# Transformer block with dilated attention, top-k indexed attention and gated MLP

A Trainium2 kernel in Tile, and a series of changes to it. Each change is traced through the code, then its result is given.

The kernel computes one block over 512 tokens, with each float32 matmul split into F32R high and low parts and run as two or three matmuls accumulated in PSUM. After projections and indexer scores, `attn_step` runs 36 steps over eight head pairs: scores, softmax, transposes one step later, and a finished head's `values` a further step later. Projection work waits in `queue` as parts, which `fill` and `drain` place between attention steps. `tc.manual_schedule` keeps the PE in code order until `pe_order.close()`, while Tile orders the other engines by dependencies, priorities and free slots. The attention pools `wp` and `ap` close before `wp2` and `fp` open for the output projection and the MLP, and `const`, `kp` and `small` stay open throughout.

## The inputs

The reference program's inputs, by name, type and shape:

~~~text
x: float32 [1, 512, 1024]
norm_mix: float32 [1, 1024]
w_in: float32 [1, 1024, 4808]
w_up_a: float32 [1, 512, 1024]
w_up_b: float32 [1, 512, 1024]
w_out: float32 [1, 1024, 1024]
norm_ffn: float32 [1, 1024]
w_gate: float32 [1, 1024, 2816]
w_up: float32 [1, 1024, 2816]
w_down: float32 [1, 2816, 1024]
norm_final: float32 [1024]
~~~

## The kernel

This version passes the check below.

~~~python
import math
from contextlib import ExitStack, contextmanager
import numpy as np
import concourse.bass as bass
import concourse.tile as tile
from concourse import mybir
from concourse._compat import with_exitstack
from concourse.masks import make_identity
F32 = mybir.dt.float32
F32R = mybir.dt.float32r
AF = mybir.ActivationFunctionType
ALU = mybir.AluOpType
P = 128
T = 512
D = 1024
KT = D // P
NB = T // P
HD = 64
NH = 8
DFF = 2816
NF = DFF // P
D_IN = 4808
TOPK = 128
EPS = 1e-6
NEG = -1.0e30
LOWEST = -3.0e38
ATTN_SCALE = HD ** -0.5
IDX_SCALE = (64 ** -0.5) * (8 ** -0.5)
QA, KA, VA, QB, KB, VB, QI, KI, WI, GA, GB = (
    0, 512, 1024, 1536, 2048, 2112, 2176, 2688, 2752, 2760, 3784)
@with_exitstack
def hybrid_block(ctx: ExitStack, tc: tile.TileContext, x, norm_mix, w_in, w_up_a, w_up_b, w_out,
                 norm_ffn, w_gate, w_up, w_down, norm_final, c_rope, c_ropeT, c_mask, out):
    nc = tc.nc
    x2 = x.rearrange("b t d -> (b t) d")
    out2 = out.rearrange("b t d -> (b t) d")
    win, wua, wub, wo = w_in[0], w_up_a[0], w_up_b[0], w_out[0]
    wg, wu, wd = w_gate[0], w_up[0], w_down[0]
    const = ctx.enter_context(tc.tile_pool(name="const", bufs=1))
    kp = ctx.enter_context(tc.tile_pool(name="kp", bufs=1))
    small = ctx.enter_context(tc.tile_pool(name="small", bufs=4))
    at_stack = ExitStack()
    wp = at_stack.enter_context(tc.tile_pool(name="wp", bufs=1))
    ap = at_stack.enter_context(tc.tile_pool(name="ap", bufs=1))
    levels = {}
    @contextmanager
    def level(n):
        saved = tc.cur_priority
        tc.cur_priority = levels.get(n, 1000000 * n)
        try:
            yield
        finally:
            levels[n] = tc.cur_priority
            tc.cur_priority = saved
    def k2(dt=F32, name="k2"):
        return kp.tile([P, 512], dt, tag="k2", bufs=K2, name=name)
    K2 = 41
    RAW, WB = 5, 8
    RAW2, WB2 = 5, 8
    NFP = 12
    TKL = 4
    VAB = 3
    LOWB = 1
    PRE = 3
    RT1, RT2, RT3 = 1, 0, 0
    PLO = [(0, 1)]
    PLOA = (1, 0, 1, 1)
    YB = 4
    DOTF = 1.5
    ident = const.tile([P, P], F32, name="ident")
    make_identity(nc, ident)
    warm = const.tile([P, 1], F32, name="warm")
    nc.scalar.activation(warm, ident[:, 0:1], AF.Sqrt)
    xs = []
    tc.cur_priority = 1000000
    def load_x(b):
        halves = []
        for h in range(2):
            t = k2(name=f"x_{b}_{h}")
            nc.sync.dma_start(t, x2[b * P:(b + 1) * P, h * 512:(h + 1) * 512])
            halves.append(t)
        return halves
    WMAX = 512
    cnt = [0]
    def chunk(src, cols, kts=KT, per=2, pool_lo=None):
        res = []
        n = sum(c for _, c in cols)
        sv = src.rearrange("(k p) c -> p k c", p=P)
        for k0 in range(0, kts, per):
            a = min(per, kts - k0)
            raw = wp.tile([P, WMAX], F32, tag="raw", bufs=RAW, name="raw")[:, :a * n].rearrange("p (a c) -> p a c", a=a)
            o = 0
            for c0, cn in cols:
                nc.sync.dma_start(raw[:, :, o:o + cn], sv[:, k0:k0 + a, c0:c0 + cn])
                o += cn
            hi = wp.tile([P, WMAX], F32R, tag="whi", bufs=WB, name="whi")[:, :a * n].rearrange("p (a c) -> p a c", a=a)
            lo = wp.tile([P, WMAX], F32R, tag="wlo", bufs=WB, name="wlo")[:, :a * n].rearrange("p (a c) -> p a c", a=a)
            nc.scalar.activation(hi, raw, AF.Copy)
            cnt[0] += 1
            who = pool_lo or PLO[0]
            eng = nc.gpsimd if who[cnt[0] % len(who)] else nc.vector
            eng.tensor_tensor(lo, raw, hi.bitcast(F32), op=ALU.subtract)
            for j in range(a):
                res.append((hi[:, j], lo[:, j]))
        return res
    def mm3(o, l, r, start, stop):
        nc.tensor.matmul(o, l[0], r[0], start=start, stop=False)
        nc.tensor.matmul(o, l[0], r[1], start=False, stop=False)
        nc.tensor.matmul(o, l[1], r[0], start=False, stop=stop)
    ps_stack = ExitStack()
    ps = ps_stack.enter_context(tc.tile_pool(name="ps", bufs=1, space=bass.MemoryType.PSUM))
    def acc(name="acc"):
        return ps.tile([P, 512], F32, tag="acc", bufs=3, name=name)
    def trp(name="tr"):
        return ps.tile([P, 512], F32, tag="tr", bufs=2, name=name)
    def sps(name="s"):
        return ps.tile([P, 512], F32, tag="s", bufs=3, name=name)
    gs = const.tile([16, P], F32, name="gs")
    nc.sync.dma_start(gs[0:8, :], norm_mix.rearrange("o (k p) -> (o k) p", p=P))
    nc.sync.dma_start(gs[8:16, :], norm_ffn.rearrange("o (k p) -> (o k) p", p=P))
    xs.append(load_x(0))
    W_I1 = chunk(win, [(QI, 256)], pool_lo=(0,))
    for b in range(1, NB):
        xs.append(load_x(b))
    rope = k2(name="rope").rearrange("p (b s d) -> p b s d", b=NB, s=2)
    nc.sync.dma_start(rope, c_rope)
    ropeT = ap.tile([P, 2, 512], F32, name="ropeT")
    nc.sync.dma_start(ropeT, c_ropeT)
    gp = trp("gp")
    nc.tensor.transpose(gp[:, :16], gs, ident[:16, :16])
    gT = const.tile([P, 16], F32, name="gT")
    nc.vector.tensor_copy(gT, gp[:, :16])
    def rstd_of(ss, n, name, r=None):
        v = small.tile([P, n], F32, tag="rstd_v", name=f"{name}_v")
        nc.vector.tensor_scalar(v, ss, 1.0 / D, EPS, op0=ALU.mult, op1=ALU.add)
        s = small.tile([P, n], F32, tag="rstd_s", name=f"{name}_s")
        nc.scalar.activation(s, v, AF.Sqrt)
        r = const.tile([P, n], F32, name=f"{name}_r") if r is None else r
        nc.vector.reciprocal(s, s)
        t = small.tile([P, n], F32, tag="rstd_t", name=f"{name}_t")
        for i in range(2):
            if n == 1:
                nc.vector.scalar_tensor_tensor(t, s, v, s, op0=ALU.mult, op1=ALU.mult)
            else:
                nc.vector.tensor_tensor(t, s, s, op=ALU.mult)
                nc.vector.tensor_tensor(t, t, v, op=ALU.mult)
            nc.vector.tensor_scalar(t, t, -0.5, 1.5, op0=ALU.mult, op1=ALU.add)
            nc.vector.tensor_tensor(r if i else s, s, t, op=ALU.mult)
        return r
    def row_bcast(r, name, alloc, pool=None):
        p_ = alloc("rb")
        for b in range(NB):
            nc.tensor.transpose(p_[:, b * P:(b + 1) * P], r[:, b:b + 1].to_broadcast([P, P]), ident)
        t = pool.tile([P, 512], F32, name=name) if pool else k2(name=name)
        nc.vector.tensor_copy(t, p_)
        return t
    hT = [(k2(F32R, f"hTh{k}"), k2(F32R, f"hTl{k}")) for k in range(KT)]
    rs1 = const.tile([P, NB], F32, name="rs1")
    def load_hT(b):
        with level(0):
            turn_x(b)
        ssh = small.tile([P, 2], F32, name="ssh")
        for h in range(2):
            jk = ap.tile([P, 512], F32, tag="sm", bufs=4, name="junk")
            nc.scalar.activation(jk, xs[b][h], AF.Square, accum_out=ssh[:, h:h + 1])
        ss = small.tile([P, 1], F32, name="ss1")
        nc.vector.tensor_tensor(ss, ssh[:, 0:1], ssh[:, 1:2], op=ALU.add)
        rstd_of(ss, 1, f"rs1{b}", rs1[:, b:b + 1])
    def turn_x(b):
        for kk in range(0, KT, 4):
            p_ = (trp if b % 2 else sps)("xT")
            for j in range(4):
                k = kk + j
                nc.tensor.transpose(p_[:, j * P:(j + 1) * P], xs[b][k // 4][:, (k % 4) * P:(k % 4 + 1) * P], ident)
            for j in range(4):
                k = kk + j
                hi, lo = hT[k]
                nc.scalar.activation(hi[:, b * P:(b + 1) * P], p_[:, j * P:(j + 1) * P], AF.Copy, scale=gT[:, k:k + 1])
                nc.vector.scalar_tensor_tensor(lo[:, b * P:(b + 1) * P], p_[:, j * P:(j + 1) * P], gT[:, k:k + 1],
                                               hi[:, b * P:(b + 1) * P].bitcast(F32), op0=ALU.mult, op1=ALU.subtract)
    queue = []
    debt = [0.0]
    def fill(us):
        debt[0] += us
        with level(3):
            while queue and debt[0] > 0:
                cost, part = queue.pop(0)
                part()
                debt[0] -= cost
        if not queue:
            debt[0] = min(debt[0], 0.0)
    def drain(until=0):
        with level(3):
            while len(queue) > until:
                queue.pop(0)[1]()
        debt[0] = 0.0
    def proj_parts(get_w, n, b, done, alloc=None):
        p_ = []
        def part(k0):
            if k0 == 0:
                p_.append(acc("proj"))
            W = get_w()
            for k in range(k0, k0 + 4):
                hi, lo = hT[k]
                mm3(p_[0][:, :n], (hi[:, b * P:(b + 1) * P], lo[:, b * P:(b + 1) * P]), W[k], k == 0, k == KT - 1)
            if k0 + 4 == KT:
                done(p_[0])
        return [(12 * n / 2400, lambda k0=k0: part(k0)) for k0 in (0, 4)]
    def lazily(make):
        got = []
        def get():
            if not got:
                got.append(make())
            return got[0]
        return get
    def rope_to(z, src, nh, b):
        r = rs1[:, b:b + 1]
        s3 = src.rearrange("p (h d) -> p h d", d=HD)
        if nh <= 4:
            t1 = k2(name="t1")
            t1, t2 = t1[:, :nh * HD], t1[:, 256:256 + nh * HD]
        else:
            t1, t2 = k2(name="t1")[:, :nh * HD], k2(name="t2")[:, :nh * HD]
        t13 = t1.rearrange("p (h d) -> p h d", d=HD)
        t23 = t2.rearrange("p (h d) -> p h d", d=HD)
        C = rope[:, b, 0, :].unsqueeze(1).to_broadcast([P, nh, HD])
        Sn = rope[:, b, 1, 0:32].unsqueeze(1).to_broadcast([P, nh, 32])
        Sp = rope[:, b, 1, 32:64].unsqueeze(1).to_broadcast([P, nh, 32])
        nc.vector.scalar_tensor_tensor(t13, s3, r, C, op0=ALU.mult, op1=ALU.mult)
        nc.vector.scalar_tensor_tensor(t23[:, :, 0:32], s3[:, :, 32:64], r, Sn, op0=ALU.mult, op1=ALU.mult)
        nc.vector.scalar_tensor_tensor(t23[:, :, 32:64], s3[:, :, 0:32], r, Sp, op0=ALU.mult, op1=ALU.mult)
        nc.gpsimd.tensor_tensor(z, t1, t2, op=ALU.add)
    HALF = [slice(0, 64), slice(64, 128)]
    HALF = [slice(0, 64), slice(64, 128)]
    def queries(z, name):
        q = [k2(F32R, f"{name}{h}") for h in range(2)]
        for h, (r, o) in enumerate((HALF, HALF[::-1])):
            nc.scalar.activation(q[h][r, :], z[r, :], AF.Copy)
            nc.vector.tensor_tensor(q[h][o, :], z[r, :], q[h][r, :].bitcast(F32), op=ALU.subtract)
        return q
    def key_pair(z, name):
        hi, lo = k2(F32R, name + "h"), k2(F32R, name + "l")
        nc.scalar.activation(hi, z, AF.Copy)
        nc.vector.tensor_tensor(lo, z, hi.bitcast(F32), op=ALU.subtract)
        return (hi, hi), lo
    def keys(z, name, heads=(0, 1)):
        hi, lo = [None, None], k2(F32R, name + "l")
        for h in heads:
            r = HALF[h]
            hi[h] = k2(F32R, f"{name}{h}")
            nc.scalar.activation(hi[h][r, :], z[r, :], AF.Copy)
            nc.scalar.activation(hi[h][HALF[1 - h], :], z[r, :], AF.Copy)
            nc.vector.tensor_tensor(lo[r, :], z[r, :], hi[h][r, :].bitcast(F32), op=ALU.subtract)
        return hi, lo
    def heads_T(zs, slot, name):
        p_ = acc(name)
        for b in range(NB):
            nc.tensor.transpose(p_[:, b * P:(b + 1) * P], zs[b][:, slot * P:(slot + 1) * P], ident)
        return p_
    def slot_parts(get_w, m, done):
        p_ = []
        def part(k0):
            if k0 == 0:
                p_.append(acc("slot"))
            W = get_w()
            for k in range(k0, k0 + 2):
                mm3(p_[0], (W[k][0][:, m * P:(m + 1) * P], W[k][1][:, m * P:(m + 1) * P]), hT[k], k == 0, k == KT - 1)
            if k0 + 2 == KT:
                done(p_[0])
        return [(6 * 512 / 2400, lambda k0=k0: part(k0)) for k0 in range(0, KT, 2)]
    def rope_T(p_):
        raw, sw, z = k2(name="raw"), k2(name="sw"), k2(name="z")
        nc.scalar.activation(raw, p_, AF.Copy)
        for i in range(4):
            o = i ^ 1
            nc.scalar.dma_start(sw[32 * i:32 * i + 32, :], raw[32 * o:32 * o + 32, :])
        (nc.vector if RT1 else nc.gpsimd).tensor_tensor(z, raw, ropeT[:, 0, :], op=ALU.mult)
        (nc.vector if RT2 else nc.gpsimd).tensor_tensor(sw, sw, ropeT[:, 1, :], op=ALU.mult)
        (nc.vector if RT3 else nc.gpsimd).tensor_tensor(z, z, sw, op=ALU.add)
        return z
    def idx_parts(get_w1, res, tiles):
        zs = lazily(lambda: [k2(name=f"z1_{b}") for b in range(2)] + [k2(name=f"z2_{b}") for b in range(NB)])
        z1 = lambda b: zs()[b // 2][:, (b % 2) * 256:(b % 2 + 1) * 256]
        z2 = lambda b: zs()[2 + b][:, :384]
        get_w2 = lazily(lambda: chunk(win, [(QI + 256, 328)], per=1))
        def done1(p_, b):
            rope_to(z1(b), p_[:, :256], 4, b)
        def done2(p_, b):
            rope_to(z2(b)[:, :320], p_[:, :320], 5, b)
            nc.gpsimd.tensor_copy(z2(b)[:, 320:384], z2(b)[:, 256:320])
            nc.vector.tensor_scalar(tiles[:, b, :], p_[:, 320:328], rs1[:, b:b + 1], IDX_SCALE, op0=ALU.mult, op1=ALU.mult)
        first = [proj_parts(get_w1, 256, b, lambda p_, b=b: done1(p_, b)) for b in range(NB)]
        second = [proj_parts(get_w2, 328, b, lambda p_, b=b: done2(p_, b)) for b in range(NB)]
        def turn(i, z, slot):
            return [(0.43, lambda: res.__setitem__(i, (queries if i else key_pair)(heads_T([z(b) for b in range(NB)], slot, f"idx{i}"), f"idx{i}")))]
        return (first, second, [turn(1, z1, 0), turn(2, z1, 1)], [turn(0, z2, 2), turn(3, z2, 0), turn(4, z2, 1)])
    def mqa_parts(res):
        ws = [lazily(lambda c=c: chunk(win, [(QB + 256 * c, 256)])) for c in range(2)] + [lazily(lambda: chunk(win, [(KB, 128)], per=4))]
        def done_q(i, p_):
            res[1 + i] = queries(rope_T(p_), f"qB{i}")
        def done_kv(p_):
            z = k2(name="kv")
            nc.scalar.activation(z, p_, AF.Copy)
            sw = k2(name="sw")
            for i in range(2):
                nc.scalar.dma_start(sw[32 * i:32 * i + 32, :], z[32 - 32 * i:64 - 32 * i, :])
            kz = k2(name="z")
            r = HALF[0]
            nc.vector.tensor_tensor(kz[r, :], z[r, :], ropeT[r, 0, :], op=ALU.mult)
            nc.vector.tensor_tensor(sw[r, :], sw[r, :], ropeT[r, 1, :], op=ALU.mult)
            nc.vector.tensor_tensor(kz[r, :], kz[r, :], sw[r, :], op=ALU.add)
            hi, lo = k2(F32R, "kBh"), k2(F32R, "kBl")
            for o in HALF:
                nc.scalar.activation(hi[o, :], kz[r, :], AF.Copy)
            for o in HALF:
                nc.vector.tensor_tensor(lo[o, :], kz[r, :], hi[r, :].bitcast(F32), op=ALU.subtract)
            res[0] = (hi, hi), lo
            kv.append(z)
        def turn_v():
            t_ = acc("vT")
            for b in range(NB):
                nc.tensor.transpose(t_[:, b * HD:(b + 1) * HD], kv[0][HALF[1], b * P:(b + 1) * P], ident[HALF[1], HALF[1]])
            v = vb()
            for b in range(NB):
                src = t_[:, b * HD:(b + 1) * HD]
                nc.scalar.activation(v[:, b, 0:64], src, AF.Copy, scale=rs1[:, b:b + 1])
                nc.vector.scalar_tensor_tensor(v[:, b, 64:128], src, rs1[:, b:b + 1],
                                               v[:, b, 0:64].bitcast(F32), op0=ALU.mult, op1=ALU.subtract)
        kv = []
        return ([slot_parts(ws[2], 0, done_kv)] +
                [slot_parts(ws[i // 2], i % 2, lambda p_, i=i: done_q(i, p_)) for i in range(4)], [(0.43, turn_v)])
    va = {}
    def va_parts(c):
        get_w = lazily(lambda: chunk(win, [(VA + 256 * c, 256)]))
        def done(p_, b):
            for pr in (2 * c, 2 * c + 1):
                if b == 0:
                    va[pr] = ap.tile([P, NB, 2, P], F32R, tag="va", bufs=VAB, name=f"va{pr}")
                src = p_[:, pr % 2 * P:(pr % 2 + 1) * P].rearrange("p (s d) -> p s d", s=2)
                vh, vl = va[pr][:, b, :, 0:64], va[pr][:, b, :, 64:128]
                nc.scalar.activation(vh, src, AF.Copy, scale=rs1[:, b:b + 1])
                nc.vector.scalar_tensor_tensor(vl, src, rs1[:, b:b + 1], vh.bitcast(F32), op0=ALU.mult, op1=ALU.subtract)
        return [proj_parts(get_w, 256, b, lambda p_, b=b: done(p_, b)) for b in range(NB)]
    qkA = {}
    def qka_parts(pr):
        get_w = lazily(lambda: chunk(win, [(QA + P * pr, P), (KA + P * pr, P)]))
        qkA[pr] = {}
        def done(m, p_):
            qkA[pr][m] = (keys if m else queries)(rope_T(p_), f"qk{m}A{pr}")
        return [slot_parts(get_w, m, lambda p_, m=m: done(m, p_)) for m in range(2)]
    def gate_parts(base, c, store):
        get_w = lazily(lambda: chunk(win, [(base + c * 256, 256)]))
        def part(m, k0, p_):
            if k0 == 0:
                p_.append(acc("gate"))
            W = get_w()
            for k in range(k0, k0 + 2):
                l = (W[k][0][:, m * P:(m + 1) * P], W[k][1][:, m * P:(m + 1) * P])
                mm3(p_[0], l, hT[k], k == 0, k == KT - 1)
            if k0 + 2 == KT:
                t = k2(name="gate")
                nc.vector.tensor_tensor(t, p_[0], rb1[0], op=ALU.mult)
                nc.scalar.activation(t, t, AF.Tanh, scale=0.5)
                store.append(t)
        res = []
        for m in range(2):
            p_ = []
            res.append([(6 * 512 / 2400, lambda m=m, k0=k0, p_=p_: part(m, k0, p_)) for k0 in range(0, KT, 2)])
        return res
    def flat(*lists):
        return [x for l in lists for x in l]
    def qk(o, q, k, half, b, w):
        r = HALF[half]
        qs = slice(b * P, (b + 1) * P)
        return [(o[:, :w], q[half][:, qs], k[0][half][:, :w]), (o[:, :w], q[half][r, qs], k[1][r, :w])]
    def qk_units(units, name):
        tiles = [sps(name) for _ in units]
        mms = [qk(t, q, k, half, b, (b + 1) * P) for t, (q, k, half, b) in zip(tiles, units)]
        for i in range(2):
            for m in mms:
                nc.tensor.matmul(*m[i], start=i == 0, stop=i == 1)
        return tiles
    zero = const.tile([P, P], F32, name="zero")
    nc.gpsimd.memset(zero, 0.0)
    maskb = {0: const.tile([P, P], F32, name="maskb0")}
    nc.gpsimd.affine_select(out=maskb[0], in_=zero, compare_op=ALU.is_ge, fill=NEG, base=0,
                            pattern=[[-1, P]], channel_multiplier=1)
    top, cur = {}, {}
    def topk_rounds(r0, r1):
        for r in range(r0, r1):
            for b in (3, 2, 1):
                w = (b + 1) * P
                src = score[b] if r == 0 else cur[b]
                nc.vector.max(top[b][:, 8 * r:8 * r + 8], src[:, :w])
            if r < TOPK // 8 - 1:
                for b in (3, 2, 1):
                    w = (b + 1) * P
                    src = score[b] if r == 0 else cur[b]
                    nc.vector.match_replace(cur[b][:, :w], top[b][:, 8 * r:8 * r + 8], src[:, :w], LOWEST)
    def topk_mask(b):
        w = (b + 1) * P
        thr = top[b][:, TOPK - 1:TOPK]
        need = small.tile([P, 1], F32, name="need")
        e0 = ap.tile([P, TOPK], F32, tag="e0", bufs=1, name="e0")
        nc.vector.tensor_scalar(e0, top[b], thr, None, op0=ALU.is_equal, op1=ALU.add, accum_out=need)
        eq = ap.tile([P, 512], F32, tag="eq", bufs=1, name="eq")[:, :w]
        nc.vector.tensor_scalar(eq, score[b][:, :w], thr, None, op0=ALU.is_equal)
        cs = cur[b][:, :w]
        nc.vector.tensor_tensor_scan(cs, eq, eq, 0.0, op0=ALU.add, op1=ALU.bypass)
        nc.vector.scalar_tensor_tensor(eq, cs, need, eq, op0=ALU.is_le, op1=ALU.mult)
        nc.vector.scalar_tensor_tensor(eq, score[b][:, :w], thr, eq, op0=ALU.is_gt, op1=ALU.add)
        nc.vector.tensor_scalar(score[b][:, :w], eq, 1.0, -NEG, op0=ALU.subtract, op1=ALU.mult)
        maskb[b] = score[b]
    PTW = 3 * 384 + 512
    def pt_view(t, j0, n, c0, c):
        v = bass.AP(tensor=t.tensor, offset=t.offset + j0 * 384 + c0, ap=[t.ap[0], [384, n], [1, c]])
        return v
    class Head:
        def __init__(self, q, k, half, mask, v, store):
            self.q, self.k, self.half, self.mask, self.v, self.store = q, k, half, mask, v, store
            self.ph = self.pl = None
        def softmax(self, p_, b):
            w = (b + 1) * P
            sm = ap.tile([P, 512], F32, tag="sm", bufs=4, name="sm")[:, :w]
            st = small.tile([P, 3], F32, name="st", bufs=8)
            nc.vector.tensor_tensor_reduce(sm, p_[:, :w], self.mask(b), -ATTN_SCALE, 3.0e38, ALU.add, ALU.min, st[:, 0:1])
            nc.scalar.activation(sm, sm, AF.Exp, bias=st[:, 0:1], scale=-1.0, accum_out=st[:, 1:2])
            nc.vector.reciprocal(st[:, 2:3], st[:, 1:2])
            nc.gpsimd.tensor_scalar(sm, sm, st[:, 2:3], 1.0, op0=ALU.mult, op1=ALU.mult)
            return sm
        def turn(self, sm, b):
            if self.ph is None:
                self.ph = ap.tile([P, PTW], F32R, tag="pth", bufs=2, name="pth")
                self.pl = ap.tile([P, PTW], F32R, tag="ptl", bufs=2, name="ptl")
            t_ = trp("pT")
            for j in range(b + 1):
                nc.tensor.transpose(t_[:, j * P:(j + 1) * P], sm[:, j * P:(j + 1) * P], ident)
            oh = pt_view(self.ph, 0, b + 1, b * P, P)
            ol = pt_view(self.pl, 0, b + 1, b * P, P)
            t3 = t_[:, :(b + 1) * P].rearrange("p (j c) -> p j c", c=P)
            nc.scalar.activation(oh, t3, AF.Copy)
            nc.vector.tensor_tensor(ol, t3, oh.bitcast(F32), op=ALU.subtract)
        def values(self):
            y = sps("y")
            for j in range(NB):
                ph, pl = (t[:, j * 512:j * 384 + 512] for t in (self.ph, self.pl))
                v = self.v(j)
                if j == NB - 1:
                    nc.tensor.matmul(y[0:64, j * P:], v[:, 0:64], pl, start=False, stop=False)
                nc.tensor.matmul(y[:, j * P:], v, ph, start=j == 0, stop=j == NB - 1)
                if j < NB - 1:
                    nc.tensor.matmul(y[0:64, j * P:], v[:, 0:64], pl, start=False, stop=False)
            low = ap.tile([64, 512], F32, tag="low", bufs=LOWB, name="low")
            nc.scalar.activation(low, y[64:128, :], AF.Copy)
            nc.vector.tensor_tensor(self.store(), y[0:64, :], low, op=ALU.add)
    heads = {}
    turning, ready = [], []
    def attn_step(t, make, us):
        units = []
        for half, u in ((0, t), (1, t - 2)):
            if 0 <= u < 32:
                if u % 4 == 0:
                    heads[half] = make(u // 4, half)
                units.append((heads[half], 3 - u % 4))
        with level(2):
            if units:
                tiles = qk_units([(h.q, h.k, h.half, b) for h, b in units], "sc")
            for h in ready:
                h.values()
            ready.clear()
            new = [(h, h.softmax(p_, b), b) for (h, b), p_ in zip(units, tiles)] if units else []
            for h, sm, b in turning:
                h.turn(sm, b)
                if b == 0:
                    ready.append(h)
            turning[:] = new
        fill(us)
    def split(y):
        yh, yl = k2(F32R, "yh"), k2(F32R, "yl")
        nc.scalar.activation(yh, y, AF.Copy)
        nc.vector.tensor_tensor(yl, y, yh.bitcast(F32), op=ALU.subtract)
        return yh, yl
    yA, yB = {}, {}
    mA, mB, mT = [], [], []
    vb = lazily(lambda: ap.tile([P, NB, P], F32R, name="vb"))
    def head_of(pr, half):
        rows = HALF[half]
        def store():
            if half == 0:
                if pr < 4:
                    yA[pr] = kp.tile([P, 512], F32, tag="y", bufs=YB, name=f"A{pr}y")
                else:
                    yB[pr - 4] = ap.tile([P, 512], F32, tag="eq" if pr == 7 else "cur", bufs=1 if pr == 7 else 3, name=f"B{pr}y")
            return (yA[pr] if pr < 4 else yB[pr - 4])[rows, :]
        if pr < 4:
            q, k = qkA[pr][0], qkA[pr][1]
            return Head(q, k, half, lambda b: lc[:, (3 - b) * P:], lambda j: va[pr][:, j, half], store)
        return Head(bT[pr - 3], bT[0], half, lambda b: maskb[b][:, :(b + 1) * P], lambda j: vb()[:, j], store)
    pe_order = ExitStack()
    pe_order.enter_context(tc.manual_schedule(engines={mybir.EngineType.PE}))
    wis = const.tile([P, NB, 8], F32, name="wis")
    idxT, bT = {}, {}
    first, second, turn1, turn2 = idx_parts(lambda: W_I1, idxT, wis)
    V0, P0 = va_parts(0), qka_parts(0)
    load_hT(0)
    load_hT(1)
    queue += first[0]
    drain()
    load_hT(2)
    queue += first[1]
    drain()
    load_hT(3)
    queue += flat(first[2], first[3], second[0], turn1[0], second[1], turn1[1], second[2], second[3], V0[0], turn2[0], V0[1], turn2[1], turn2[2])
    drain()
    rb1 = [row_bcast(rs1, "rb1", acc)]
    for i in range(2):
        nc.gpsimd.tensor_tensor(ropeT[:, i, :], ropeT[:, i, :], rb1[0], op=ALU.mult)
    lc = ap.tile([P, 512], F32, name="lc")
    nc.sync.dma_start(lc, c_mask)
    queue += flat(V0[2], V0[3], *P0)
    score = {}
    for b in (3, 2, 1):
        w = (b + 1) * P
        score[b] = sc = ap.tile([P, 512], F32, tag="score", bufs=3, name=f"score{b}")
        for hp in range(4):
            for s, p_ in enumerate(qk_units([(idxT[1 + hp], idxT[0], s, b) for s in range(2)], "dots")):
                h = 2 * hp + s
                rl = ap.tile([P, 512], F32, tag="sm", bufs=4, name="relu")
                nc.scalar.activation(rl[:, :w], p_[:, :w], AF.Relu)
                if h == 0:
                    nc.vector.tensor_scalar(sc[:, :w], rl[:, :w], wis[:, b, h:h + 1], None, op0=ALU.mult)
                else:
                    nc.vector.scalar_tensor_tensor(sc[:, :w], rl[:, :w], wis[:, b, h:h + 1], sc[:, :w], op0=ALU.mult, op1=ALU.add)
            fill(DOTF)
        nc.gpsimd.affine_select(out=sc[:, b * P:w], in_=sc[:, b * P:w], compare_op=ALU.is_ge, fill=LOWEST, base=0,
                                pattern=[[-1, P]], channel_multiplier=1)
    drain()
    for b in (3, 2, 1):
        top[b] = const.tile([P, TOPK], F32, name=f"top{b}")
        cur[b] = ap.tile([P, 512], F32, tag="cur", bufs=3, name=f"cur{b}")
    with level(TKL):
        topk_rounds(0, TOPK // 8)
        for b in (3, 2, 1):
            topk_mask(b)
    PLO[0] = PLOA
    P1, P2, P3 = [qka_parts(pr) for pr in (1, 2, 3)]
    V1 = va_parts(1)
    B, TV = mqa_parts(bT)
    G = [gate_parts(base, c, store) for base, store in ((GA, mA), (GB, mB)) for c in range(4)]
    queue += flat(*P1, *P2, *P3, *V1, *B, TV)
    for g in G:
        queue += flat(*g)
    total = len(queue)
    until = {t: total - queue.index(part) - 1 for t, part in ((3, P1[1][-1]), (7, P2[1][-1]), (11, P3[1][-1]), (15, TV[0]))}
    until[16] = until[15]
    drain(total - queue.index(P1[0][PRE]) - 1)
    costs = sum(c for c, _ in queue[:len(queue) - until[16]])
    qa = costs / 16
    qb = sum(c for c, _ in queue[len(queue) - until[16]:]) / 18
    for t in range(36):
        if t in until and len(queue) > until[t]:
            drain(until[t])
        attn_step(t, head_of, qa if t < 16 else qb)
    with level(2):
        for h in ready:
            h.values()
    drain()
    pe_order.close()
    def up_tile(W, y, m, p_):
        for k in range(4):
            l = (W[k][0][:, m * P:(m + 1) * P], W[k][1][:, m * P:(m + 1) * P])
            mm3(p_, l, y[k], k == 0, k == 3)
        return p_
    at_stack.close()
    ps_stack.close()
    tc.cur_priority = 8000000
    ps2 = ctx.enter_context(tc.tile_pool(name="ps2", bufs=8, space=bass.MemoryType.PSUM))
    wp = ctx.enter_context(tc.tile_pool(name="wp2", bufs=1))
    fp = ctx.enter_context(tc.tile_pool(name="fp", bufs=1))
    RAW, WB = RAW2, WB2
    def acc(name="o"):
        return ps2.tile([P, 512], F32, tag="o", bufs=7, name=name)
    def acc8(name):
        return ps2.tile([P, 512], F32, tag="o8", bufs=1, name=name)
    PLO[0] = (0, 1)
    x1 = [load_x(b) for b in range(NB)]
    yA = [split(yA[i]) for i in range(4)]
    for c in range(4):
        U = chunk(wua, [(c * 256, 256)], kts=4)
        for j in range(2):
            t = mA[2 * c + j]
            u_ = up_tile(U, yA, j, acc("up"))
            nc.vector.scalar_tensor_tensor(t, t, 1.0, u_, op0=ALU.add, op1=ALU.mult)
    yB = [split(yB[i]) for i in range(4)]
    for c in range(4):
        U = chunk(wub, [(c * 256, 256)], kts=4)
        for j in range(2):
            m = 2 * c + j
            t, t2 = mA[m], mB[m]
            u_ = up_tile(U, yB, j, acc("up"))
            nc.vector.scalar_tensor_tensor(t2, t2, 1.0, u_, op0=ALU.add, op1=ALU.mult)
            nc.vector.tensor_tensor(t, t, t2, op=ALU.add)
            hi, lo = k2(F32R, f"mh{m}"), k2(F32R, f"ml{m}")
            nc.scalar.activation(hi, t, AF.Copy)
            nc.vector.tensor_tensor(lo, t, hi.bitcast(F32), op=ALU.subtract)
            mT.append((hi, lo))
    ssh2 = const.tile([P, NB, 2], F32, name="ssh2")
    h2 = []
    for h in range(2):
        W = chunk(wo, [(512 * h, 512)], per=1)
        po = [acc("x1") for b in range(NB)]
        for k in range(KT):
            for b in range(NB):
                mm3(po[b], (mT[k][0][:, b * P:(b + 1) * P], mT[k][1][:, b * P:(b + 1) * P]), W[k], k == 0, k == KT - 1)
        for b in range(NB):
            nc.vector.scalar_tensor_tensor(x1[b][h], po[b], 0.5, x1[b][h], op0=ALU.mult, op1=ALU.add)
        for k in range(4 * h, 4 * h + 4):
            t_ = acc("x1T")
            for b in range(NB):
                nc.tensor.transpose(t_[:, b * P:(b + 1) * P], x1[b][h][:, (k % 4) * P:(k % 4 + 1) * P], ident)
            hi, lo = k2(F32R, f"h2h{k}"), k2(F32R, f"h2l{k}")
            nc.scalar.activation(hi, t_, AF.Copy, scale=gT[:, 8 + k:9 + k])
            nc.vector.scalar_tensor_tensor(lo, t_, gT[:, 8 + k:9 + k], hi.bitcast(F32), op0=ALU.mult, op1=ALU.subtract)
            h2.append((hi, lo))
        for b in range(NB):
            jk = k2(name="junk")
            nc.scalar.activation(jk, x1[b][h], AF.Square, accum_out=ssh2[:, b, h:h + 1])
    ss2 = const.tile([P, NB], F32, name="ss2")
    nc.vector.tensor_tensor(ss2, ssh2[:, :, 0], ssh2[:, :, 1], op=ALU.add)
    rs2 = rstd_of(ss2, NB, "rs2")
    rb2 = row_bcast(rs2, "rb2", acc8, fp)
    gF = fp.tile([P, D], F32, name="gF")
    actT = []
    for f in range(0, NF, 2):
        G = []
        W = chunk(wg, [(f * P, 256)])
        for j in range(2):
            p_ = acc("g")
            for k in range(KT):
                mm3(p_, (W[k][0][:, j * P:(j + 1) * P], W[k][1][:, j * P:(j + 1) * P]), h2[k], k == 0, k == KT - 1)
            g = fp.tile([P, 512], F32, tag="g", bufs=3, name="g")
            nc.vector.tensor_tensor(g, p_, rb2, op=ALU.mult)
            nc.scalar.activation(g, g, AF.Silu)
            G.append(g)
        W = chunk(wu, [(f * P, 256)])
        for j in range(2):
            p_ = acc("u")
            for k in range(KT):
                mm3(p_, (W[k][0][:, j * P:(j + 1) * P], W[k][1][:, j * P:(j + 1) * P]), h2[k], k == 0, k == KT - 1)
            u = fp.tile([P, 512], F32, tag="u", bufs=2, name="u")
            nc.vector.tensor_tensor(u, p_, rb2, op=ALU.mult)
            nc.vector.tensor_tensor(u, u, G[j], op=ALU.mult)
            if f < NFP:
                hi, lo = fp.tile([P, 512], F32R, name=f"ah{f + j}"), fp.tile([P, 512], F32R, name=f"al{f + j}")
            else:
                hi, lo = [(kp.tile([P, 512], F32R, tag="y", bufs=YB, name=f"a{n}{f + j}") if f + j >= NF - 4 else k2(F32R, f"a{n}{f + j}")) for n in "hl"]
            nc.scalar.activation(hi, u, AF.Copy)
            nc.vector.tensor_tensor(lo, u, hi.bitcast(F32), op=ALU.subtract)
            actT.append((hi, lo))
    nc.sync.dma_start(gF, bass.AP(tensor=norm_final.tensor, offset=norm_final.offset, ap=[[0, P], [1, D]]))
    po = {(b, h): (acc8 if (b, h) == (0, 0) else acc)(f"o{b}{h}") for b in range(NB) for h in range(2)}
    LAST = 4
    W = {}
    for f in range(NF):
        for h in range(2):
            W[f, h] = chunk(wd[f * P:(f + 1) * P], [(512 * h, 512)], kts=1, per=1)[0]
        if f < NF - LAST:
            for b in range(NB):
                for h in range(2):
                    mm3(po[b, h], (actT[f][0][:, b * P:(b + 1) * P], actT[f][1][:, b * P:(b + 1) * P]), W[f, h], f == 0, False)
    for b in range(NB):
        ss = small.tile([P, 2], F32, name="ss3")
        for h in range(2):
            for f in range(NF - LAST, NF):
                mm3(po[b, h], (actT[f][0][:, b * P:(b + 1) * P], actT[f][1][:, b * P:(b + 1) * P]), W[f, h], False, f == NF - 1)
            o = x1[b][h]
            nc.vector.tensor_tensor(o, po[b, h], o, op=ALU.add)
            jk = fp.tile([P, 512], F32, tag="g", bufs=3, name="jk")
            nc.scalar.activation(jk, o, AF.Square, accum_out=ss[:, h:h + 1])
            nc.gpsimd.tensor_tensor(o, o, gF[:, h * 512:(h + 1) * 512], op=ALU.mult)
        ss3 = small.tile([P, 1], F32, name="ss3s")
        nc.vector.tensor_tensor(ss3, ss[:, 0:1], ss[:, 1:2], op=ALU.add)
        rs3 = rstd_of(ss3, 1, f"rs3_{b}")
        nc.vector.tensor_scalar(x1[b][0], x1[b][0], rs3, None, op0=ALU.mult)
        nc.sync.dma_start(out2[b * P:(b + 1) * P, 0:512], x1[b][0])
        nc.scalar.activation(x1[b][1], x1[b][1], AF.Copy, scale=rs3)
        nc.sync.dma_start(out2[b * P:(b + 1) * P, 512:1024], x1[b][1])
def _constants():
    half = HD // 2
    inv = (10000.0 ** (-np.arange(half) / half)).astype(np.float32)
    ang = np.arange(T, dtype=np.float32)[:, None] * inv[None, :]
    c, s = np.cos(ang.astype(np.float64)), np.sin(ang.astype(np.float64))
    tab = np.stack([np.concatenate([c, c], 1), np.concatenate([-s, s], 1)], 1).astype(np.float32)
    tabT = np.ascontiguousarray(np.tile(tab.transpose(2, 1, 0), (2, 1, 1)))
    tab = np.ascontiguousarray(tab.reshape(NB, P, 2, HD).transpose(1, 0, 2, 3))
    d = 384 + np.arange(P)[:, None] - np.arange(512)[None, :]
    n = (d <= 128).astype(int) + (d % 4 == 0) + (d % 16 == 0)
    n[d < 0] = 0
    mask = np.where(n > 0, np.log(np.maximum(n, 1)) / ATTN_SCALE, NEG).astype(np.float32)
    return tab, tabT, mask
_INS = ['x', 'norm_mix', 'w_in', 'w_up_a', 'w_up_b', 'w_out', 'norm_ffn', 'w_gate', 'w_up', 'w_down', 'norm_final']
_OUTS = [((1, 512, 1024), 'float32')]
def kernel(**inputs):
    import concourse.bacc as _bacc
    from concourse.bass_utils import run_bass_kernel_spmd as _run
    nc = _bacc.Bacc("TRN2", target_bir_lowering=False, num_devices=1)
    arrays, args = {}, []
    c_rope, c_ropeT, c_mask = _constants()
    given = {name: np.ascontiguousarray(inputs[name]) for name in _INS}
    given.update(c_rope=c_rope, c_ropeT=c_ropeT, c_mask=c_mask)
    for name, a in given.items():
        arrays[f"in_{name}"] = a
        args.append(nc.dram_tensor(f"in_{name}", a.shape, mybir.dt.from_np(a.dtype), kind="ExternalInput").ap())
    for i, (shape, dtype) in enumerate(_OUTS):
        args.append(nc.dram_tensor(f"out_{i}", shape, mybir.dt.from_np(np.dtype(dtype)), kind="ExternalOutput").ap())
    with tile.TileContext(nc) as tc:
        hybrid_block(tc, *args)
    r = _run(nc, [arrays], core_ids=[0])
    return r.results[0]["out_0"]
~~~

## The check

Each version is built for the chip and then run in the instruction-level simulator with its race detector on. The run must end, and the outputs must be finite and agree with the reference within bounds. A version can fail by a data race (a PSUM bank conflict among them), a semaphore race, a deadlock, NaN or inf, wrong values, a read of memory that it has not written, or a refusal by the build. The simulator fills memory that was never written with NaN and refuses most reads of bytes that still belong to an earlier tile. Tile gives a tile its slot at its first write; tiles of one tag take their slots in the order in which the code first writes them, while other ready work may be reordered; a deadlock over slots is found when the kernel is built.

## Change 1, to the kernel above

~~~diff
--- before.py
+++ after.py
@@ -122,9 +122,9 @@
     W_I1 = chunk(win, [(QI, 256)], pool_lo=(0,))
     for b in range(1, NB):
         xs.append(load_x(b))
-    rope = k2(name="rope").rearrange("p (b s d) -> p b s d", b=NB, s=2)
+    rope = const.tile([P, NB, 2, HD], F32, name="rope")
     nc.sync.dma_start(rope, c_rope)
-    ropeT = ap.tile([P, 2, 512], F32, name="ropeT")
+    ropeT = const.tile([P, 2, 512], F32, name="ropeT")
     nc.sync.dma_start(ropeT, c_ropeT)
     gp = trp("gp")
     nc.tensor.transpose(gp[:, :16], gs, ident[:16, :16])
@@ -515,7 +515,7 @@
     rb1 = [row_bcast(rs1, "rb1", acc)]
     for i in range(2):
         nc.gpsimd.tensor_tensor(ropeT[:, i, :], ropeT[:, i, :], rb1[0], op=ALU.mult)
-    lc = ap.tile([P, 512], F32, name="lc")
+    lc = const.tile([P, 512], F32, name="lc")
     nc.sync.dma_start(lc, c_mask)
     queue += flat(V0[2], V0[3], *P0)
     score = {}
@@ -547,11 +547,11 @@
     V1 = va_parts(1)
     B, TV = mqa_parts(bT)
     G = [gate_parts(base, c, store) for base, store in ((GA, mA), (GB, mB)) for c in range(4)]
-    queue += flat(*P1, *P2, *P3, *V1, *B, TV)
+    queue += flat(*P1, *P2, *V1, *P3, *B, TV)
     for g in G:
         queue += flat(*g)
     total = len(queue)
-    until = {t: total - queue.index(part) - 1 for t, part in ((3, P1[1][-1]), (7, P2[1][-1]), (11, P3[1][-1]), (15, TV[0]))}
+    until = {t: total - queue.index(part) - 1 for t, part in ((3, P1[1][-1]), (7, V1[3][-1]), (11, P3[1][-1]), (15, TV[0]))}
     until[16] = until[15]
     drain(total - queue.index(P1[0][PRE]) - 1)
     costs = sum(c for c, _ in queue[:len(queue) - until[16]])
~~~

The change allocates `rope`, `ropeT` and `lc` from `const`, queues `V1` ahead of `P3`, and makes the step-7 entry of `until` name `V1[3][-1]`. Two things are to be checked: whether the enlarged `const` fits in SBUF beside the other pools open in each phase, and whether `va[3]` can get one of the `VAB` slots without `V1`'s matmuls waiting on `values` calls behind them in PE order.

`rope` is 4·2·64 floats, 2 KiB a partition; `ropeT` is 4 KiB and `lc` 2 KiB. `const` grows by 8 KiB to 12, and `ap` gives up 6. `kp` stays at 90, because `bufs=K2` reserves 41 slots whether or not `rope` uses one. Without the diff the first phase holds `const` 4, `small` 1.2, `kp` 90, `wp` 42 and `ap` 70.5 KiB: 207.7. The Trainium skill ("SBUF — State Buffer") gives about 208 usable. The net 2 KiB makes 209.7, so `ap`, opened last, does not fit. Later, `wp2` 42 and `fp` 64 beside 103.2 make 209.2, also too much.

Parts ahead of `TV` cost 1.28 and `qa` is 61.87/16 = 3.87, so the fills of steps 0 to 6 place 22 parts; `V1` is parts 13 to 20. `va[0]` is last read by `values` in `attn_step(7)`. `va[3]` waits for it, `V1[0]` to `V1[2]` keep three `acc` slots, and `V1[3]` blocks the PE ahead of that call: a deadlock.

Pools are laid out while `hybrid_block` is traced; slots are assigned when `TileContext` exits. The layout fails first.

Verdict: the build refuses it.

Result: the version was refused by the build.

~~~text
ValueError: Not enough space for pool "ap" with 64.5 kb per partition, max_allocated=0 in MemoryType.SB. There was 62.625 kb per partition left
  Pool allocated at kernel.py:44
  line 717, in kernel: hybrid_block(tc, *args)
~~~

## Change 2, to the kernel above

~~~diff
--- before.py
+++ after.py
@@ -122,9 +122,9 @@
     W_I1 = chunk(win, [(QI, 256)], pool_lo=(0,))
     for b in range(1, NB):
         xs.append(load_x(b))
-    rope = k2(name="rope").rearrange("p (b s d) -> p b s d", b=NB, s=2)
+    rope = const.tile([P, NB, 2, HD], F32, name="rope")
     nc.sync.dma_start(rope, c_rope)
-    ropeT = ap.tile([P, 2, 512], F32, name="ropeT")
+    ropeT = const.tile([P, 2, 512], F32, name="ropeT")
     nc.sync.dma_start(ropeT, c_ropeT)
     gp = trp("gp")
     nc.tensor.transpose(gp[:, :16], gs, ident[:16, :16])
~~~

The change allocates `rope` as a four-dimensional tile of its own in `const`, in place of a rearranged `k2` tile, and moves `ropeT` from `ap` to `const`. Two things are to be checked: whether `const`, `kp`, `small`, `wp` and `ap` together fit in an SBUF partition with `K2` at 41, and whether the `k2` tiles written after `rope`'s former place still get their slots without a cyclic wait.

`rope` holds 4·2·64 floats, 2 KiB a partition, and `ropeT` 2·512 floats, 4 KiB. `const` therefore rises by 6 KiB to about 10. `ap` loses only `ropeT`. `kp` loses nothing: `bufs=K2` reserves 41 slots of 2 KiB, and with four `y` slots it stays at 90 KiB. Without the diff `ap` needs 70.5 KiB: `pth` and `ptl` 26, `va` 12, `sm` 8, `score` 6, `cur` 6, `ropeT` 4, four 2 KiB tiles, `e0` 0.5. Adding `const` 4, `small` 1.2, `kp` 90 and `wp` 42 gives 207.7.

The Trainium skill ("SBUF — State Buffer") puts the usable partition at about 208 KiB. The diff adds 2 KiB net, so the five pools ask for 209.7, and `ap`, the last of them opened, finds too little room.

The `k2` slots are no obstacle: the diff takes one tile out of the tag and adds none. Once `turn_x` and the squares have read the eight `x` tiles, `hT` holds 16, the `z1` and `z2` tiles 6 and `idxT` 10: 32 of 41, with room for `t1` and `t2`. The layout alone refuses this version.

Verdict: the build refuses it.

Result: the version was refused by the build.

~~~text
ValueError: Not enough space for pool "ap" with 66.5 kb per partition, max_allocated=0 in MemoryType.SB. There was 64.625 kb per partition left
  Pool allocated at kernel.py:44
  line 717, in kernel: hybrid_block(tc, *args)
~~~

## Change 3, to the kernel above

~~~diff
--- before.py
+++ after.py
@@ -551,7 +551,7 @@
     for g in G:
         queue += flat(*g)
     total = len(queue)
-    until = {t: total - queue.index(part) - 1 for t, part in ((3, P1[1][-1]), (7, P2[1][-1]), (11, P3[1][-1]), (15, TV[0]))}
+    until = {t: total - queue.index(part) - 1 for t, part in ((3, P1[1][-1]), (7, V1[3][-1]), (11, P3[1][-1]), (15, TV[0]))}
     until[16] = until[15]
     drain(total - queue.index(P1[0][PRE]) - 1)
     costs = sum(c for c, _ in queue[:len(queue) - until[16]])
~~~

The change makes the step-7 entry of `until` name `V1[3][-1]` instead of `P2[1][-1]`, with the queue order unchanged. Two things are to be checked: whether the `k2` tiles of `P3` get slots from readers that precede them in PE order, and whether `va[3]` gets its slot without `V1`'s matmuls waiting on reads of `va[0]` that `attn_step` emits after that drain.

In `k2`, `hT` holds 16 slots and `rb1` one. Each `qkA[pr]` keeps two query and three key tiles, so four pairs keep 20, and `rope_T` adds `raw`, `sw` and `z`: 40 of 41. The scratch is read only by ACT, DVE, GpSimd and DMA. No `P3` tile needs a slot that a later score matmul must free.

The fills of steps 0 to 6 place 22 parts of 1.28 at `qa` = 61.87/16: `P1[1]`, `P2`, `P3` and both parts of `V1[0]`. At step 7 `drain(until[t])` now places the other six parts of `V1` before `attn_step(7)`. Pair 0's half 1 finishes its softmax at step 5 and its `turn` at step 6, so its `values`, the last reader of `va[0]`, comes inside `attn_step(7)`.

`va[0]`, `va[1]` and `va[2]` hold the `VAB` = 3 slots, so `va[3]` waits for that `values`. `V1[0]`, `V1[1]` and `V1[2]` each hold an `acc` slot, not fully read until `va[3]` has its place. `V1[3]`'s first matmul wants a fourth `acc` of three and, in PE order, stands before that `values`. Neither can move.

Verdict: it deadlocks.

Result: the version deadlocked.

~~~text
DeadlockException: Deadlock detected!
Tile whi_2056 (needed by I-2058, InstActivation from kernel.py::98) is waiting for a slot of tag 'whi' (without tag= or offset=, a tile's tag is its name) of pool 'wp' (bufs=8); all of that tag's slots are held by whi_1778, whi_1784, whi_1790, whi_1796, whi_1964, whi_1970, whi_2044, whi_2050.
Tile va3_1827 (needed by I-1828, InstActivation from kernel.py::341) is waiting for a slot of tag 'va' of pool 'ap' (bufs=3); all of that tag's slots are held by va0_714, va1_717, va2_1824.
Tile raw_2241 (needed by I-2242, InstDMACopy from kernel.py::94) is waiting for a slot of tag 'raw' (without tag= or offset=, a tile's tag is its name) of pool 'wp' (bufs=5); all of that tag's slots are held by raw_2054, raw_2060, raw_2223, raw_2229, raw_2235.
[cut]
~~~

## Change 4, to the kernel above

~~~diff
--- before.py
+++ after.py
@@ -122,7 +122,7 @@
     W_I1 = chunk(win, [(QI, 256)], pool_lo=(0,))
     for b in range(1, NB):
         xs.append(load_x(b))
-    rope = k2(name="rope").rearrange("p (b s d) -> p b s d", b=NB, s=2)
+    rope = ap.tile([P, NB, 2, HD], F32, name="rope")
     nc.sync.dma_start(rope, c_rope)
     ropeT = ap.tile([P, 2, 512], F32, name="ropeT")
     nc.sync.dma_start(ropeT, c_ropeT)
@@ -547,11 +547,11 @@
     V1 = va_parts(1)
     B, TV = mqa_parts(bT)
     G = [gate_parts(base, c, store) for base, store in ((GA, mA), (GB, mB)) for c in range(4)]
-    queue += flat(*P1, *P2, *P3, *V1, *B, TV)
+    queue += flat(*P1, *P2, *V1, *P3, *B, TV)
     for g in G:
         queue += flat(*g)
     total = len(queue)
-    until = {t: total - queue.index(part) - 1 for t, part in ((3, P1[1][-1]), (7, P2[1][-1]), (11, P3[1][-1]), (15, TV[0]))}
+    until = {t: total - queue.index(part) - 1 for t, part in ((3, P1[1][-1]), (7, V1[3][-1]), (11, P3[1][-1]), (15, TV[0]))}
     until[16] = until[15]
     drain(total - queue.index(P1[0][PRE]) - 1)
     costs = sum(c for c, _ in queue[:len(queue) - until[16]])
~~~

The change gives `rope` its own tile in `ap` instead of a `k2` slot, queues `V1` before `P3`, and points the step-7 entry of `until` at `V1[3][-1]`. Two things are to be checked: whether `V1`'s writes of `va[3]` depend on no `values` call placed after `V1`'s remaining matmuls in PE order, and whether `ap` with `rope` fits in SBUF beside `const`, `kp`, `small` and `wp`.

Each part ahead of `TV` costs 1.28 and `qa` is 61.87/16 = 3.87, so the fills of steps 0 to 6 place 22 parts: 4 of `P1[1]`, 8 of `P2`, 8 of `V1`, 2 of `P3`. The last read of `va[0]` is pair 0's half 1 `values` in `attn_step(7)`, behind all of `V1`. `va[3]` waits for that slot, `V1[0]` to `V1[2]` keep the three `acc` slots, and `V1[3]` blocks the PE before the `values` call. That dependence is a circular wait.

Another fault is met earlier. `rope` adds 4·2·64 floats, 2 KiB, to an `ap` of 70.5 KiB, while `kp` still reserves `K2` = 41 slots and four `y` slots, 90 KiB. With `const` 4, `small` 1.2 and `wp` 42, the total goes from 207.7 to 209.7 KiB. The Trainium skill ("SBUF — State Buffer") gives about 208 usable, so `ap`, opened last, does not fit.

Pools are laid out while `hybrid_block` is traced, and slots are assigned only when `TileContext` exits. The build stops at `ap` before the wait over `va` can arise.

Verdict: the build refuses it.

Result: the version was refused by the build.

~~~text
ValueError: Not enough space for pool "ap" with 72.5 kb per partition, max_allocated=0 in MemoryType.SB. There was 70.625 kb per partition left
  Pool allocated at kernel.py:44
  line 717, in kernel: hybrid_block(tc, *args)
~~~
